# A change to a kernel

A Trainium2 kernel in raw Bass. Each change is traced through the code before it is run; then its result is given, and at the end why.

## The inputs

From the reference program:

~~~python
D_MODEL = 1024
BATCH = 1
SEQ = 512
DEPTH = 2
GRID_W = 64
CTX_LEN = 256
HEAD_DIM = 64
N_HEADS = D_MODEL // HEAD_DIM
A_HEADS = 3 * N_HEADS // 8
A_KV = 2
B_HEADS = N_HEADS // 4
C_HEADS = N_HEADS - A_HEADS - B_HEADS
C_KV = 2
MIX_WIDTH = N_HEADS * HEAD_DIM
WINDOW = 128
A_BLOCK = 128
NA_KH = 8
NA_KW = 16
NA_QCOLS = 16
NA_SLAB = NA_QCOLS + NA_KW
C_BLOCK = 128
FFN_HIDDEN = ((8 * D_MODEL + 3 * 256 - 1) // (3 * 256)) * 256
ROPE_THETA = 10000.0
EPS = 1e-6
NEG_INF = -1e30
_IN_WIDTHS = (A_HEADS * HEAD_DIM, A_KV * HEAD_DIM, A_KV * HEAD_DIM,
              B_HEADS * HEAD_DIM, B_HEADS * HEAD_DIM, B_HEADS * HEAD_DIM,
              C_HEADS * HEAD_DIM, C_KV * HEAD_DIM, C_KV * HEAD_DIM)
IN_WIDTH = sum(_IN_WIDTHS)
IN_SPLIT_POINTS = tuple(int(v) for v in np.cumsum(_IN_WIDTHS)[:-1])
kernel_name = 'hymba_style_diffusion_hybrid_block'
_drawn_inputs = setup_inputs
def setup_inputs(seed: int = 0) -> dict:
    key = jax.random.key(seed)
    ks = jax.random.split(key, 17)
    f32 = jnp.float32
    def nrm(k, shape, s):
        return jax.random.normal(k, shape, f32) * s
    return {
        'x': nrm(ks[0], (BATCH, SEQ, D_MODEL), 1.0),
        'c': nrm(ks[1], (BATCH, D_MODEL), 1.0),
        'ctx': nrm(ks[2], (BATCH, CTX_LEN, D_MODEL), 1.0),
        'c_ctx': nrm(ks[3], (D_MODEL,), 1.0),
        'w_mod': nrm(ks[4], (DEPTH, D_MODEL, 6 * D_MODEL), 0.5 * D_MODEL ** -0.5),
        'b_mod': nrm(ks[5], (DEPTH, 6 * D_MODEL), 0.01),
        'norm_attn': 1.0 + nrm(ks[6], (DEPTH, D_MODEL), 0.01),
        'norm_ffn': 1.0 + nrm(ks[7], (DEPTH, D_MODEL), 0.01),
        'w_in': nrm(ks[8], (DEPTH, D_MODEL, IN_WIDTH), D_MODEL ** -0.5),
        'qk_norm': 1.0 + nrm(ks[9], (DEPTH, 6, HEAD_DIM), 0.01),
        'sink': nrm(ks[10], (DEPTH, A_HEADS), 0.5),
        'rpb': nrm(ks[11], (DEPTH, B_HEADS, 2 * NA_KH - 1, 2 * NA_KW - 1), 0.1),
        'w_out': nrm(ks[12], (DEPTH, MIX_WIDTH, D_MODEL), MIX_WIDTH ** -0.5),
        'w_gate': nrm(ks[13], (DEPTH, D_MODEL, FFN_HIDDEN), D_MODEL ** -0.5),
        'w_up': nrm(ks[14], (DEPTH, D_MODEL, FFN_HIDDEN), D_MODEL ** -0.5),
        'w_down': nrm(ks[15], (DEPTH, FFN_HIDDEN, D_MODEL), FFN_HIDDEN ** -0.5),
    }
def setup_inputs(seed=0):
    import zlib
    import numpy as np
    out = dict(_drawn_inputs(seed))
    spreads = {}
    factors = {'b_mod': 4.519, 'norm_attn': 8.0, 'norm_ffn': 8.0, 'qk_norm': 8.0, 'sink': 8.0, 'rpb': 8.0}
    for name, (base, spread) in spreads.items():
        noise = np.random.default_rng([zlib.crc32(name.encode()), seed]).standard_normal(out[name].shape)
        drawn = base * np.exp(spread * noise) if base else spread * noise
        out[name] = __import__('jax').numpy.asarray(drawn.astype(out[name].dtype))
    for name, factor in factors.items():
        out[name] = (out[name] * factor).astype(out[name].dtype)
    return out
~~~

## The kernel

This version passes the check below. Parts that the changes do not touch are left out, as marked.

~~~python
from contextlib import ExitStack
import numpy as np
import concourse.bass as bass
from concourse import mybir
F32 = mybir.dt.float32
I32 = mybir.dt.int32
F32R = mybir.dt.float32r
F16 = mybir.dt.float16
BF16 = mybir.dt.bfloat16
ALU = mybir.AluOpType
ACT = mybir.ActivationFunctionType
AX_X = mybir.AxisListType.X
P = 128
D = 1024
KT = D // P
LAT, CTX = 512, 256
TOK = LAT + CTX
DEPTH = 2
GRID_W, ROWS = 64, 8
HD = 64
FT = 22
CHUNKS = [8, 8, 6]
# ... lines 23 to 28 left out
N_MOD = 6 * KT
# ... lines 30 to 34 left out
ATTN_MOD = [(0, m) for m in range(MOD_FIRST, FFN_GATE)]
LATE = ([(0, m, 2, 2) for m in range(FFN_GATE, N_MOD, 2)] + [(1, m, 2, 2) for m in range(0, MOD_FIRST, 2)]
# ... lines 37 to 117 left out
    before = [p for p in STEPS[:g] if p["layer"] == s["layer"]][-2:]
# ... lines 119 to 121 left out
    return sum(what(s) for s in STEPS[:g])
# ... lines 123 to 151 left out
def trunk(nc, x, c, ctx, c_ctx, w_mod, b_mod, norm_attn, norm_ffn, w_in, qk_norm, sink, rpb, w_out,
# ... lines 153 to 155 left out
    with ExitStack() as stack:
        at = [(nc.sbuf_base + 63) // 64 * 64]
        def place(name, shape, dt, where=None):
            size = (2 if dt in (F16, BF16) else 4) * int(np.prod(shape[1:]))
            addr = at[0] if where is None else where
            if where is None:
                at[0] += (size + 63) // 64 * 64
            return nc.alloc_sbuf_tensor_at(name, shape, dt, offset=addr)
        def sem(name):
            return stack.enter_context(nc.semaphore(name))
        x_t = place("x_t", [P, KT, TOK], F32)
        raw_w = [place(f"raw_w{i}", [P, 8, P], F32) for i in range(2)]
        split_w = [place(f"split_w{i}", [P, 2, 8, P], F32R) for i in range(2)]
# ... lines 169 to 172 left out
        ones16 = place("ones16", [P, P], BF16)
# ... lines 174 to 183 left out
        score_scale = place("score_scale", [P, 3, DEPTH * 3], F32)
        v_max = place("v_max", [P, DEPTH * 4, 2], F32)
        v_scale = place("v_scale", [P, DEPTH * 4, 2], F32)
        act_scale = place("act_scale", [P, DEPTH, 3], F32)
        act_bound = place("act_bound", [P, 4 * KT], F32)
# ... lines 189 to 194 stand in the diff
        fold = place("fold", [4, 2], F32)
        inv_tok = [place(f"inv_tok{i}", [P, 12], F32) for i in range(2)]
        root_tok = [place(f"root_tok{i}", [P, 12], F32) for i in range(2)]
        sinks = place("sinks", [P, DEPTH * 6], F32)
        mod = place("mod", [P, DEPTH, N_MOD, 2], F32)
        gain = place("gain", [P, DEPTH, 2, KT, 2], F32)
        norm_at = at[0]
# ... lines 202 to 215 left out
        b0 = at[0]
        v = place("v", [P, 64 * 128], F16)
        ks = place("ks", [P, 8, 2, TOK], F16)
        qs = place("qs", [P, 16, TOK], F16)
        window32 = place("window32", [P, 2, P], F32, b0 + 45056)
        inv_row = [place(f"inv_row{i}", [12, P], F32, b0 + 46080 + i * 512) for i in range(2)]
        for i, where in enumerate((a0, b0 + 24576, b0 + 47104, b0)):
# ... lines 223 to 229 stand in the diff
        q_raw = [place(f"q_raw{i}", [P, TOK], F32, c0 + 10240 + i * 3072) for i in range(2)]
        q_sin = place("q_sin", [P, LAT], F32, c0 + 16384)
        q_split = [place(f"q_split{i}", [P, 2, TOK], F16, c0 + 18432 + i * 3072) for i in range(2)]
        scaled = [place(f"scaled{i}", [P, TOK], F32, c0 + 16384 + i * 3072) for i in range(2)]
        scaled_ffn = [place(f"scaled_ffn{i}", [P, TOK], F32, c0 + 8192 + i * 3072) for i in range(2)]
        mod_rows = place("mod_rows", [2, MOD_FIRST * P], F32, c0 + 2048)
        mod_chunk = [place(f"mod_chunk{i}", [P, 8, 2 * P], F32, b0 + 49152 + i * 8192) for i in range(2)]
# ... lines 237 to 242 stand in the diff
        pair_w = [place(f"pair_w{i}", [P, 2, 2, 8, P], F16, where)
                  for i, where in enumerate((b0 + 30720, b0 + 39936, a0 + 24576, a0 + 32768))]
# ... lines 245 to 249 left out
        acc = [stack.enter_context(nc.psum_tensor(f"acc{i}", [P, 1024], F32)) for i in range(2)]
        side = stack.enter_context(nc.psum_tensor("side", [P, 1024], F32))
# ... lines 252 to 259 left out
        raw_in = [sem(f"raw_in{i}") for i in range(2)]
# ... lines 261 to 273 left out
        filled, zeros_set = sem("filled"), sem("zeros_set")
        pair_in = [sem(f"pair_in{i}") for i in range(4)]
# ... lines 276 to 281 stand in the diff
        masks_ready, sinks_ready = sem("masks_ready"), sem("sinks_ready")
        scale_step, rows_ready, scale_ps, scale_ready = sem("scale_step"), sem("rows_ready"), sem("scale_ps"), sem("scale_ready")
# ... lines 284 to 303 left out
        silu_done, prod_done, hid_hi, hid_lo = sem("silu_done"), sem("prod_done"), sem("hid_hi"), sem("hid_lo")
# ... lines 305 to 310 left out
        def u_out(l):
            return u_in(l) + 16 + (len(ATTN_MOD) if l == 0 else 0)
        def u_gate(l, ch):
            return u_out(l) + KT + sum(2 * n + KT for n in CHUNKS[:ch])
        def u_down(l, ch):
            return u_gate(l, ch) + 2 * CHUNKS[ch]
        def u_pair(l, f, s):
            ch = sum(f >= sum(CHUNKS[:c + 1]) for c in range(len(CHUNKS)))
            return u_gate(l, ch) + 2 * (f - sum(CHUNKS[:ch])) + s
        ring = []
        for ll in range(DEPTH):
# ... lines 322 to 329 stand in the diff
        def freed(u):
            r = ring_of[u]
            return ring[r - 2][0] + 1 if r >= 2 else None
        def width(l):
            return TOK if l < DEPTH - 1 else LAT
        def parts(w):
            return [(0, 0, LAT), (1, LAT, TOK)][:1 if w == LAT else 2]
# ... lines 337 to 347 left out
        def _(sp):
# ... lines 349 to 356 left out
            def load_in(l, j):
                u = u_in(l) + j
                for half in range(2):
                    c_ = QKV[j][3][half]
                    sp.dma_start(raw_w[u % 2][:, :, 64 * half:64 * half + 64],
                                 w_in[l, :, c_:c_ + 64].rearrange("(k p) n -> p k n", p=P)
                                 ).then_inc(raw_in[u % 2], 16)
# ... lines 364 to 372 left out
            sp.dma_start(sinks[:, :], bass.AP(sink.tensor, 0, [[0, P], [1, DEPTH * 6]])).then_inc(consts_in, 16)
# ... lines 374 to 377 left out
            sp.dma_start(bias_dram.rearrange("a (b c) -> a b c", c=64), zeros[0:n_rows, :, :].broadcast_to((n_rows, 12, 64))).then_inc(zero_in, 16)
            def load_mod(n):
                ll, m = ATTN_MOD[n]
                u = u_mod(n)
                sp.wait_ge(split_ready, u - 1)
                sp.dma_start(raw_w[u % 2][:, :, :], w_mod[ll, :, P * m:P * m + P].rearrange("(k p) n -> p k n", p=P)
                             ).then_inc(raw_in[u % 2], 16)
# ... lines 385 to 424 left out
            for l in range(DEPTH):
                def load_out(j):
                    u = u_out(l) + j
                    sp.wait_ge(split_ready, ring_of[u] - 1)
                    for half in range(2):
                        rows = raw_w[u % 2][64 * half:64 * half + 64]
                        for k0, n, r0, step in ((0, 3, 192 * half, 64), (3, 2, 384 + 64 * half, 128), (5, 3, 640 + 192 * half, 64)):
                            src = bass.AP(w_out.tensor, (l * D + r0) * D + P * j, [[D, 64], [step * D, n], [1, P]])
                            sp.dma_start(rows[:, k0:k0 + n, :], src).then_inc(raw_in[u % 2], 16)
                for j in range(16):
# ... lines 435 to 440 stand in the diff
                        sp.dma_start(bass.AP(bias_dram.tensor, 1, [[768, n_rows], [49, 16], [1, 31]]),
                                     bass.AP(rpb.tensor, 0, [[31, n_rows], [0, 16], [1, 31]])).then_inc(bias_rows_in, 16)
# ... lines 443 to 468 left out
                sp.wait_ge(unit_done, u_in(l) + 16)
# ... lines 470 to 484 left out
                def load_pair(f):
                    if f < 2:
                        sp.wait_ge(ot_ps, l * KT + 1)
                    elif f < 4:
                        sp.wait_ge(unit_done, u_out(l) + KT)
                    else:
                        sp.wait_ge(pair_ready, 2 * (l * FT + f - 1))
                    for s, w in enumerate((w_gate, w_up)):
# ... lines 493 to 503 stand in the diff
                        load_pair(j - 2)
                for ch, n in enumerate(CHUNKS):
# ... lines 506 to 515 stand in the diff
            sp.wait_ge(out_in, 64)
        @block.gpsimd
        def _(pool):
            pool.memset(ones[:, :], 1.0).then_inc(filled, 1)
            pool.memset(eps[:, :], EPS).then_inc(filled, 1)
            pool.memset(ones16[:, :], 1.0).then_inc(filled, 1)
            pool.memset(zeros[:, :, :], 0.0).then_inc(zeros_set, 1)
            def split(u, n):
                slot = u % 2
                pool.wait_ge(raw_in[slot], landed(u))
                if freed(u):
                    pool.wait_ge(unit_done, freed(u))
                pool.tensor_scalar(split_w[slot][:, 0, 0:n, :], raw_w[slot][:, 0:n, :], 1.0, 0.0,
                                   ALU.mult, ALU.add).then_inc(hi_w, 1)
                pool.wait_ge(hi_w, ring_of[u] + 1)
                pool.tensor_tensor(split_w[slot][:, 1, 0:n, :], raw_w[slot][:, 0:n, :],
                                   split_w[slot][:, 0, 0:n, :].bitcast(F32), ALU.subtract).then_inc(split_ready, 1)
            for l in range(DEPTH):
                def rope_cos(j):
# ... lines 535 to 541 left out
                    pool.tensor_tensor(q_raw[qi % 2][:, 0:LAT], q_n[i % 2][:, :], cos[:, :], ALU.mult).then_inc(q_cos_ready, 1)
# ... lines 543 to 553 left out
                def bias_tables(h, i):
                    if h == 0 and i == 0:
# ... lines 556 to 558 left out
                        pool.wait_ge(unit_done, u_in(l) + 16)
                    if i == 0:
                        pool.tensor_scalar(wide[:, h, :, :], wide[:, h, :, :], score_scale[:, 1, 3 * l + 1:3 * l + 2], 0.0,
                                           ALU.mult, ALU.add).then_inc(bias_x8, 1)
# ... lines 563 to 574 left out
                def take_output(k):
# ... lines 576 to 586 left out
                    if s["local"]:
                        pool.tensor_tensor(o[:, 0:4, s["o"]:s["o"] + HD], o_sum[gk % 2][:, :, :], r, ALU.mult).then_inc(o_ready, 1)
                    else:
                        pool.tensor_tensor(o[:, 4:6, s["o"]:s["o"] + 2 * HD].rearrange("p t (h d) -> p t h d", h=2),
                                           o_sum[gk % 2][:, :, :].rearrange("p (t h) d -> p t h d", h=2),
                                           r.rearrange("p (t h) d -> p t h d", h=2), ALU.mult).then_inc(o_ready, 1)
# ... lines 593 to 615 left out
                def split_pair(f, s):
                    n = 2 * (l * FT + f) + s
                    raw, w = pair_raw[home(f)][:, s, :, :], pair_w[home(f)]
                    pool.wait_ge(weight_hi, n + 1)
                    pool.tensor_scalar(raw, raw, weight_scale[:, 1, 2 * f + s:2 * f + s + 1], 0.0, ALU.mult, ALU.add
                                       ).then_inc(weight_mul, 1)
                    pool.wait_ge(weight_mul, n + 1)
                    pool.tensor_tensor(w[:, s, 1, :, :], raw, w[:, s, 0, :, :], ALU.subtract).then_inc(pair_ready, 1)
                for j in range(1 + l, KT):
                    split(u_out(l) + j, 8)
                split_pair(0, 0)
# ... lines 627 to 646 stand in the diff
            pe.wait_ge(ident_in, 16)
            pe.transpose(small[:, 0:P], rows_v[:, :], ident[:, :])
            pe.transpose(small[:, P:P + N_ROWS], rows_c[:, :], ident[0:N_ROWS, 0:N_ROWS]).then_inc(vec_ps, 1)
# ... lines 650 to 658 left out
            pe.transpose(side[:, 0:N_ROWS], rows_s[:, :], ident[0:N_ROWS, 0:N_ROWS]).then_inc(scale_ps, 1)
# ... lines 660 to 670 left out
            def modulation(n):
# ... lines 672 to 681 left out
                pe.wait_ge(split_ready, ring_of[u] + 1)
# ... lines 683 to 686 left out
                mm.then_inc(unit_done, 1)
# ... lines 688 to 724 left out
            def dense_tile(slot, weights, k, n, moving, w, wait_low=None):
# ... lines 726 to 732 left out
                if k == n - 1:
                    mm.then_inc(unit_done, 1)
            def dense(slot, weights, n, moving, w, each_k=None):
                for k in range(n):
                    if each_k:
                        each_k(k)
                    dense_tile(slot, weights, k, n, moving, w)
# ... lines 740 to 746 left out
            def sum_weights(l, f):
# ... lines 748 to 752 left out
                    pe.wait_ge(filled, 3)
                if f == 0:
# ... lines 755 to 760 stand in the diff
                    pe.wait_ge(vec_ready, 1)
                    first_modulations(0)
# ... lines 763 to 944 left out
                for j in range(KT):
                    u = u_out(l) + j
                    pe.wait_ge(split_ready, ring_of[u] + 1)
# ... lines 948 to 952 left out
                    if j == 0:
                        pe.wait_ge(bound_step, 3 * (l + 1))
                        pe.matmul(mod_ps[:, 2:3], ones[:, :], act_scale[:, l, 0:1], start=True, stop=True).then_inc(bound_ps, 1)
# ... lines 956 to 959 left out
                for ch, n in enumerate(CHUNKS):
                    f0 = sum(CHUNKS[:ch])
                    pe.wait_ge(resid, 32 * l + KT * (ch + 1) - 1)
                    def late_modulation(i):
                        pe.wait_ge(mod_step, sum(LATE_STEPS[:i + 1]))
# ... lines 965 to 973 left out
                    def gate_up(f):
                        n = l * FT + f
                        for s, drained in ((0, silu_done), (1, prod_done)):
# ... lines 977 to 979 left out
                            if s == 1:
                                pe.wait_ge(resid, 32 * l + KT * (ch + 1))
# ... lines 982 to 986 left out
                    for f in range(f0, f0 + n):
                        if f == 0:
                            pe.wait_ge(pair_ready, 2 * (l * FT + 1))
                            if l:
                                pe.wait_ge(silu_done, l * FT)
                                pe.wait_ge(prod_done, l * FT)
                            pe.wait_ge(resid, 32 * l + KT)
                            dense_pair([pair_w[home(0)][:, s, :, :, :] for s in range(2)], act16, width(l), act_tile, act_tile_low)
                        else:
# ... lines 996 to 1001 stand in the diff
                    def hidden_tile(k):
                        if k in (0, n - 1):
                            pe.wait_ge(hid_lo, l * FT + f0 + (n - 1 if k == 0 else n))
                    def last_down(k):
# ... lines 1006 to 1016 stand in the diff
                pe.wait_ge(resid, 32 * DEPTH)
                if t >= 2:
                    pe.wait_ge(y_act if t % 2 == 0 else y_dve, t // 2)
                for k in range(KT):
                    mm = pe.transpose(acc[t % 2][:, P * k:P * k + P], x_t[:, k, P * t:P * t + P], ident[:, :])
                mm.then_inc(y_ps, 1)
        @block.scalar
        def _(sc):
# ... lines 1025 to 1037 left out
            for k in range(0, KT, 2):
                sc.wait_ge(xt_ps, k + 1)
                sc.activation(x_t[:, k, :], acc[0][:, 0:TOK], ACT.Copy).then_inc(xt_act, 1)
            def squares(nu, w, ready, between=None):
                for k in range(KT):
                    if between:
                        between(k)
                    ready(k)
                    if k == 0:
                        if nu % 2:
                            sc.wait_ge(q_normed, N_QK * (nu // 2 + 1))
                        elif nu:
                            sc.wait_ge(scaled_ready, nu * KT)
                    elif k >= 3:
                        sc.wait_ge(ssq_part, nu * N_ADD + k - 2)
                    elif nu % 2:
                        sc.wait_ge(q_ssq, N_QK * (nu // 2 + 1))
                    elif nu:
                        sc.wait_ge(ssq_done, nu)
                    dst = sq[k % 2] if k else inv
                    sc.activation(dst[:, 0:w], x_t[:, k, 0:w], ACT.Square).then_inc(sq_ready, 1)
# ... lines 1059 to 1074 left out
            for l in range(DEPTH):
                def ready(k, l=l):
# ... lines 1077 to 1079 left out
                            sc.wait_ge(filled, 2)
                    else:
                        sc.wait_ge(resid, 32 * l - KT + k + 1)
# ... lines 1083 to 1089 stand in the diff
                    sc.activation(mod_rows[:, 512 * i:512 * i + 512], src, ACT.Copy).then_inc(mod_rows_ready, 1)
                if l == 0:
                    take_rows(0)
# ... lines 1093 to 1106 left out
                def take_row(j):
# ... lines 1108 to 1114 left out
                    sc.activation(inv_row[i % 2][0:n, :], mod_ps[0:n, 32:32 + P], ACT.Copy).then_inc(q_row, 1)
# ... lines 1116 to 1124 left out
                def round_high(j):
# ... lines 1126 to 1132 left out
                    sc.activation(q_split[i % 2][:, 0, 0:w], q_raw[i % 2][:, 0:w], ACT.Copy).then_inc(t_hi, 1)
                for j in range(16):
                    take_root(j - 1)
                    swap_halves(j - 3)
                    if j < 16:
                        kind, t, _, _ = QKV[j]
                        slot = (u_in(l) + j) % 2
                        raw = raw_q[j % 3]
                        w = TOK if kind[0] != "q" else width(l)
                        sc.wait_ge(unit_done, u_in(l) + j + 1)
# ... lines 1143 to 1167 left out
                def softmax(g):
# ... lines 1169 to 1174 left out
                    sc.activation(prob[g % 3][:, 1 - s["sink"]:1 + n], src, ACT.Exp, bias=stat[:, 1, i:i + 1],
                                  scale=score_scale[:, 0, gi:gi + 1], accum_out=stat[:, 2, i:i + 1]).then_inc(exps, 1)
                def take_modulation(n):
                    ps = turned_at[BANK_AT["m", n] % 3]
                    if n < len(ATTN_MOD):
                        sc.wait_ge(unit_done, u_mod(n) + 1)
                    if n:
                        ll, m = ATTN_MOD[n - 1]
# ... lines 1183 to 1185 left out
                    if n < len(ATTN_MOD):
                        sc.activation(mod_row[n % 2][:, :], ps[0:4, 0:P], ACT.Copy).then_inc(mod_row_ready, 1)
                def turned_high(g):
# ... lines 1189 to 1191 left out
                    for c, (a, b) in enumerate(s["chunks"], upto(g, n_chunks)):
                        sc.wait_ge(prob_ps, c + 1)
                        sc.activation(prob_t[g % 4][:, 0, a:b], turned_at[BANK_AT["p", c] % 3][:, 0:b - a], ACT.Copy).then_inc(prob_hi, 1)
# ... lines 1195 to 1221 left out
                def square_pair(f):
                    loads = sum(home(p) == home(f) for p in range(f + 1)) + l * sum(home(p) == home(f) for p in range(FT))
                    for s in range(2):
                        sc.wait_ge(pair_in[home(f)], 32 * loads)
                        if l or f or s:
                            sc.wait_ge(weight_sq, 2 * (l * FT + f) + s)
                        sc.activation(squares_out[:, :], pair_raw[home(f)][:, s, :, :].rearrange("p k n -> p (k n)"), ACT.Square,
                                      accum_out=weight_sum[:, 2 * f + s:2 * f + s + 1]).then_inc(weight_sq, 1)
                def round_pair(f):
                    sc.wait_ge(weight_scaled, l * FT + f + 1)
                    if f >= 4:
                        sc.wait_ge(unit_done, u_pair(l, f - 2, 1) + 1)
                    elif f >= 2:
                        sc.wait_ge(unit_done, u_out(l) + KT)
# ... lines 1236 to 1241 stand in the diff
                    if k in (4, 5):
                        round_pair(k - 4)
                squares(2 * l + 1, w, lambda k: sc.wait_ge(resid, 32 * l + k + 1), first_pairs)
                take_norm_root(2 * l + 1, w)
                shifted(2 * l + 1, l, w)
                def late_chunk(i, part):
                    for h, (which, half) in enumerate(LATE_HALVES):
                        if which != i or half != part:
                            continue
                        ll, m = LATE[i][0], LATE[i][1] + 2 * half
                        if h >= 2:
                            sc.wait_ge(mod_half, h - 1)
                        sc.dma_start(mod_chunk[h % 2][:, :, :],
                                     w_mod[ll, :, P * m:P * (m + 2)].rearrange("(k p) n -> p k n", p=P)
                                     ).then_inc(mod_chunk_in[h % 2], 16)
                for ch, n in enumerate(CHUNKS):
                    f0 = sum(CHUNKS[:ch])
# ... lines 1259 to 1264 stand in the diff
                        sc.activation(silu_g[:, 0:w], acc[0][:, 0:w], ACT.Silu, scale=weight_scale[:, 2, 2 * f:2 * f + 1]
                                      ).then_inc(silu_done, 1)
                        if l == 0 and f in LATE_AT:
                            late_chunk(LATE_AT.index(f), 1)
                        sc.wait_ge(prod_done, l * FT + f + 1)
# ... lines 1270 to 1275 stand in the diff
        @block.vector
        def _(ve):
            def power_of_two(x):
                return ve.tensor_scalar(x.bitcast(I32), x.bitcast(I32), 0x7F800000, None, ALU.bitwise_and)
            ve.wait_ge(vec_ps, 1)
            ve.tensor_copy(vecs[:, :], small[:, 0:P + N_ROWS]).then_inc(vec_ready, 1)
            ve.tensor_reduce(row_max[0:N_ROWS, 0:1], rows_c[:, :], AX_X, ALU.max, apply_absolute_value=True).then_inc(scale_step, 1)
# ... lines 1283 to 1285 left out
            ve.tensor_scalar(row_max[0:N_ROWS, 1:2], row_max[0:N_ROWS, 0:1], 2.0 ** -11, 2.0 ** -30, ALU.mult, ALU.max).then_inc(scale_step, 1)
            ve.wait_ge(scale_step, 3)
            ve.reciprocal(row_max[0:N_ROWS, 2:3], row_max[0:N_ROWS, 1:2]).then_inc(scale_step, 1)
            ve.wait_ge(scale_step, 4)
            ve.wait_ge(filled, 2)
            ve.tensor_scalar(rows_s[:, :], ones[0:N_ROWS, :], row_max[0:N_ROWS, 2:3], None, ALU.mult).then_inc(rows_ready, 1)
            for k in range(1, KT, 2):
                ve.wait_ge(xt_ps, k + 1)
                ve.tensor_copy(x_t[:, k, :], acc[1][:, 0:TOK]).then_inc(xt_dve, 1)
            ve.wait_ge(scale_ps, 1)
            ve.tensor_copy(q_scale[:, :], side[:, 0:N_ROWS]).then_inc(scale_ready, 1)
            def modulations(i):
# ... lines 1298 to 1305 left out
                ve.scalar_tensor_tensor(out=gain[:, 0, 0, k0:k1, :], in0=mod[:, 0, KT + k0:KT + k1, :], scalar=1.0, in1=g,
                                        op0=ALU.add, op1=ALU.mult).then_inc(gain_ready, 1)
                ve.wait_ge(gain_ready, i + 1)
            def gains(l, which):
                m0, n = KT * (1 + 3 * which), 1 if (l, which) == (1, 1) else 2
                g = vecs[:, 64 * l + 48 + KT * which:64 * l + 56 + KT * which].rearrange("p (m a) -> p m a", a=1).broadcast_to((P, KT, n))
                ve.scalar_tensor_tensor(out=gain[:, l, which, :, 0:n], in0=mod[:, l, m0:m0 + KT, 0:n], scalar=1.0, in1=g,
                                        op0=ALU.add, op1=ALU.mult).then_inc(gain_ready, 1)
# ... lines 1314 to 1347 left out
            def normed(nu, l, w):
# ... lines 1349 to 1358 left out
                def lo(k):
                    ve.wait_ge(h_hi, nu * KT + k + 1)
                    for b, a0_, a1_ in parts(w):
                        high = rounded[:, 0, k, a0_:a1_]
# ... lines 1363 to 1382 left out
            def residual(slot, xk, l, gate_tile, w):
                for b, a0_, a1_ in parts(w):
                    i = ve.scalar_tensor_tensor(out=xk[:, a0_:a1_], in0=acc[slot][:, a0_:a1_], scalar=gate_tile[:, b:b + 1],
                                                in1=xk[:, a0_:a1_], op0=ALU.mult, op1=ALU.add)
                i.then_inc(resid, 1)
            for l in range(DEPTH):
# ... lines 1389 to 1419 left out
                def norm_tile(j):
# ... lines 1421 to 1430 left out
                    raw = raw_q[j % 3]
# ... lines 1432 to 1516 left out
                def turned_low(g):
                    s = STEPS[g]
                    for c, (a, b) in enumerate(s["chunks"], upto(g, n_chunks)):
                        ve.wait_ge(prob_hi, c + 1)
                        ve.tensor_tensor(prob_t[g % 4][:, 1, a:b], turned_at[BANK_AT["p", c] % 3][:, 0:b - a], prob_t[g % 4][:, 0, a:b],
                                         ALU.subtract).then_inc(prob_lo, 1)
                def sum_outputs(k):
# ... lines 1524 to 1526 left out
                    ve.reciprocal(stat[:, 3, i:i + 4], stat[:, 2, i:i + 4]).then_inc(r_denom, 1)
# ... lines 1528 to 1560 left out
                ve.tensor_reduce(act_scale[:, l, 0:1], act_bound[:, 0:2 * nb * KT], AX_X, ALU.add).then_inc(bound_step, 1)
                def scale_activations():
                    ve.wait_ge(bound_ps, l + 1)
                    back, scale = act_scale[:, l, 1:2], act_scale[:, l, 2:3]
                    ve.tensor_scalar(act_bound[:, 0:1].bitcast(I32), mod_ps[:, 2:3].bitcast(I32), 24, 23, ALU.logical_shift_right,
                                     ALU.logical_shift_left).then_inc(act_scaled, 1)
                    ve.wait_ge(act_scaled, 5 * l + 1)
                    ve.tensor_scalar(back, act_bound[:, 0:1], 2.0 ** 50, 2.0 ** -63, ALU.mult, ALU.max).then_inc(act_scaled, 1)
                    ve.wait_ge(act_scaled, 5 * l + 2)
                    ve.reciprocal(scale, back).then_inc(act_scaled, 1)
                    ve.wait_ge(act_scaled, 5 * l + 3)
                    ve.tensor_scalar(ffn_gain, ffn_gain, scale, None, ALU.mult).then_inc(act_scaled, 1)
                    ve.tensor_scalar(ffn_shift, ffn_shift, scale, None, ALU.mult).then_inc(act_scaled, 1)
                def scale_weights(f):
                    n, cols = l * FT + f, slice(2 * f, 2 * f + 2)
                    ve.wait_ge(weight_ps, n + 1)
                    ve.tensor_scalar(weight_bits[:, :].bitcast(I32), mod_ps[:, 0:2].bitcast(I32), 24, 23, ALU.logical_shift_right,
                                     ALU.logical_shift_left).then_inc(scale_bits, 1)
                    ve.wait_ge(scale_bits, n + 1)
                    ve.tensor_scalar(weight_scale[:, 0, cols], weight_bits[:, :], 2.0 ** 50, 2.0 ** -63, ALU.mult, ALU.max
                                     ).then_inc(scale_back, 1)
# ... lines 1582 to 1587 stand in the diff
                    if m in (3, 4):
                        i = ve.scalar_tensor_tensor(out=act[:, 1, m, 0:LAT].rearrange("p (r c) -> p c r", r=ROWS),
                                                    in0=(side, acc[1])[m % 2][:, 0:LAT].rearrange("p (c r) -> p c r", r=ROWS), scalar=vs,
                                                    in1=act[:, 0, m, 0:LAT].rearrange("p (r c) -> p c r", r=ROWS).bitcast(F32),
                                                    op0=ALU.mult, op1=ALU.subtract)
# ... lines 1593 to 1599 left out
                for j in range(KT):
                    ve.wait_ge(unit_done, u_out(l) + j + 1)
# ... lines 1602 to 1610 left out
                for ch, n in enumerate(CHUNKS):
                    f0 = sum(CHUNKS[:ch])
                    def product(f):
                        n = l * FT + f
                        if n:
# ... lines 1616 to 1628 stand in the diff
                        ve.tensor_tensor(mod[:, ll, m:m + tiles, 0:streams], small[:, 0:4].rearrange("p (a b) -> p a b", b=streams),
                                         vecs[:, 64 * ll + m:64 * ll + m + tiles].rearrange("p (m a) -> p m a", a=1
                                                                                            ).broadcast_to((P, tiles, streams)),
                                         ALU.add).then_inc(mod_late, 1)
                    def late_modulation(i):
# ... lines 1634 to 1636 left out
                        for h, (which, half) in enumerate(LATE_HALVES):
# ... lines 1638 to 1640 left out
                            for k in range(KT):
                                for b in range(streams):
# ... lines 1643 to 1650 left out
                                    else:
                                        s = ve.scalar_tensor_tensor(**kw, in1=kw["out"], op0=ALU.mult, op1=ALU.add)
                                    s.then_inc(mod_step, 1)
                            ve.wait_ge(mod_step, step + 1)
# ... lines 1655 to 1660 stand in the diff
                            late_modulation(LATE_AT.index(f))
                    if l == 0 and ch == 0:
                        ve.wait_ge(mod_late, N_LATE_GATE)
# ... lines 1664 to 1670 stand in the diff
                                add_late(len(LATE) - 3 + j // 2)
                            if j == 4:
                                ve.wait_ge(mod_late, len(LATE))
                                gains(1, 0)
                                gains(1, 1)
# ... lines 1676 to 1682 stand in the diff
N_ROWS = 2 * KT + DEPTH * 6
N_VECS = 4 + 3 * DEPTH
# ... lines 1685 to 1722 left out
~~~

## The check

Each version is built for the chip and then run in the instruction-level simulator with its race detector on. The run must end, and the outputs must be finite and agree with the reference within bounds. A version can fail by a data race, a semaphore race, a deadlock, NaN or inf, wrong values, a read of memory that it has not written, or a refusal by the build. The simulator fills memory that was never written with NaN and refuses most reads of bytes that still belong to an earlier tile.

## Change 1, to the kernel above

~~~diff
--- before.py
+++ after.py
@@ -189,6 +189,13 @@
         weight_sum = place("weight_sum", [P, 2 * FT], F32)
         weight_bits = place("weight_bits", [P, 2], F32)
         weight_scale = place("weight_scale", [P, 3, 2 * FT], F32)
+        prod_scale = place("prod_scale", [P, FT], F32)
+        hid_scale = place("hid_scale", [P, FT], F32)
+        hid_share = place("hid_share", [P, 8], F32)
+        hid_top = place("hid_top", [P, 2], F32)
+        down_sum = place("down_sum", [P, 4], F32)
+        down_scale = place("down_scale", [P, 3], F32)
+        down_gate = place("down_gate", [P, 4, 2], F32)
         vecs = place("vecs", [P, P + N_ROWS], F32)
         silu_c = place("silu_c", [P, 2 * KT], F32)
         silu4 = place("silu4", [P, KT, 4], F32R)
@@ -223,7 +230,7 @@
             mod_start[i] = place(f"mod_start{i}", [P, 8, 4 * P], F32, where)
         c0 = at[0]
         o = place("o", [P, 6, D], F32)
-        hidden = place("hidden", [P, 2, 8, TOK], F32R, b0)
+        hidden = place("hidden", [P, 2, 8, TOK], F16, b0)
         tokens = place("tokens", [P, 6, D], F32, b0)
         raw_q = [place(f"raw_q{i}", [P, TOK], F32, (c0, c0 + 3072, b0 + 40960)[i]) for i in range(3)]
         q_n = [place(f"q_n{i}", [P, LAT], F32, c0 + 6144 + i * 2048) for i in range(2)]
@@ -237,6 +244,9 @@
         mod_acc = [place(f"mod_acc{i}", [P, 4 * P], F32, c0 + 6144 + i * 2048) for i in range(2)]
         silu_g = place("silu_g", [P, TOK], F32, c0)
         prod = place("prod", [P, TOK], F32, c0 + 3072)
+        down_raw = [place(f"down_raw{i}", [P, 8, P], F32, b0 + 24576 + 4096 * i) for i in range(2)] + raw_w
+        down_w = [place(f"down_w{i}", [P, 2, 8, P], F16, b0 + 32768 + 4096 * i) for i in range(4)]
+        squares_down = place("squares_down", [P, 8 * P], BF16, norm_at + 2 * 4 * TOK)
         squares_out = place("squares_out", [P, 8 * P], BF16, c0 + 22528)
         pair_raw = [place(f"pair_raw{i}", [P, 2, 8, P], F32, where)
                     for i, where in enumerate((b0, b0 + 15360, a0 + 40960, c0 + 14336))]
@@ -276,6 +286,10 @@
         weight_sq, weight_ps, scale_bits, weight_scaled = sem("weight_sq"), sem("weight_ps"), sem("scale_bits"), sem("weight_scaled")
         weight_hi, weight_mul, pair_ready = sem("weight_hi"), sem("weight_mul"), sem("pair_ready")
         scale_back = sem("scale_back")
+        hid_scaled, hid_step = sem("hid_scaled"), sem("hid_step")
+        down_in = [sem(f"down_in{i}") for i in range(4)]
+        down_sq, down_ps, down_bits, down_step = sem("down_sq"), sem("down_ps"), sem("down_bits"), sem("down_step")
+        down_scaled, down_hi, down_ready = sem("down_scaled"), sem("down_hi"), sem("down_ready")
         bound_step, bound_ps, act_scaled = sem("bound_step"), sem("bound_ps"), sem("act_scaled")
         hi_w, split_ready, unit_done = sem("hi_w"), sem("split_ready"), sem("unit_done")
         vec_ps, vec_ready, silu_c_ready = sem("vec_ps"), sem("vec_ready"), sem("silu_c_ready")
@@ -322,8 +336,11 @@
             ring += [(u_in(ll) + j, 2) for j in range(16)]
             ring += [(u_mod(n), 1) for n in range(len(ATTN_MOD) if ll == 0 else 0)]
             ring += [(u_out(ll) + j, 6) for j in range(KT)]
-            ring += [(u_down(ll, ch) + j, 1) for ch in range(len(CHUNKS)) for j in range(KT)]
         ring_of = {u: r for r, (u, _) in enumerate(ring)}
+        def n_down(l, ch, j):
+            return (l * len(CHUNKS) + ch) * KT + j
+        def u_of_down(r):
+            return u_down(r // (len(CHUNKS) * KT), r // KT % len(CHUNKS)) + r % KT
         def landed(u):
             r = ring_of[u]
             return 16 * sum(loads for _, loads in ring[r % 2:r + 1:2])
@@ -435,6 +452,8 @@
                     u = u_in(l) + j
                     if u >= 2:
                         sp.wait_ge(split_ready, ring_of[u] - 1)
+                        if l and j < 2:
+                            sp.wait_ge(down_ready, n_down(l - 1, len(CHUNKS) - 1, KT - 2 + u % 2) + 1)
                         load_in(l, j)
                     if u == 2:
                         sp.wait_ge(zero_in, 16)
@@ -493,11 +512,15 @@
                         sp.dma_start(pair_raw[home(f)][:, s, :, :],
                                      w[l, :, f * P:f * P + P].rearrange("(k p) n -> p k n", p=P)).then_inc(pair_in[home(f)], 16)
                 def load_down(ch, j):
-                    u, n, f0 = u_down(l, ch) + j, CHUNKS[ch], sum(CHUNKS[:ch])
-                    sp.wait_ge(split_ready, ring_of[u] - 1)
-                    sp.dma_start(raw_w[u % 2][:, 0:n, :],
+                    r, n, f0 = n_down(l, ch, j), CHUNKS[ch], sum(CHUNKS[:ch])
+                    if r >= 4:
+                        sp.wait_ge(down_ready, r - 3)
+                    if ch == 0 and j == 0:
+                        sp.wait_ge(split_ready, ring_of[u_out(l) + KT - 1] + 1)
+                        sp.wait_ge(unit_done, u_pair(l, 1, 1) + 1)
+                    sp.dma_start(down_raw[r % 4][:, 0:n, :],
                                  w_down[l, f0 * P:(f0 + n) * P, P * j:P * j + P].rearrange("(k p) n -> p k n", p=P)
-                                 ).then_inc(raw_in[u % 2], 16)
+                                 ).then_inc(down_in[r % 4], 16)
                 for j in range(0 if l == 0 else 2, KT):
                     load_out(j)
                     if j in (2, 3):
@@ -506,10 +529,15 @@
                     f0 = sum(CHUNKS[:ch])
                     for f in range(f0 + 2, f0 + n):
                         load_pair(f)
-                    for j in range(KT):
+                        if f == f0 + n - 2:
+                            for j in range(3):
+                                load_down(ch, j)
+                    load_down(ch, 3)
+                    if f0 + n < FT:
+                        load_pair(f0 + n)
+                        load_pair(f0 + n + 1)
+                    for j in range(4, KT):
                         load_down(ch, j)
-                        if j < 2 and f0 + n < FT:
-                            load_pair(f0 + n + j)
             for t in range(4):
                 sp.wait_ge(y_act if t % 2 == 0 else y_dve, t // 2 + 1)
                 sp.dma_start(out[0, P * t:P * t + P, :], tokens[:, t, :]).then_inc(out_in, 16)
@@ -627,20 +655,23 @@
                 split_pair(0, 1)
                 split_pair(1, 0)
                 split_pair(1, 1)
+                def split_down(ch, j):
+                    r, n = n_down(l, ch, j), CHUNKS[ch]
+                    pool.wait_ge(down_hi, r + 1)
+                    pool.tensor_tensor(down_w[r % 4][:, 1, 0:n, :], down_raw[r % 4][:, 0:n, :], down_w[r % 4][:, 0, 0:n, :],
+                                       ALU.subtract).then_inc(down_ready, 1)
                 for ch, n in enumerate(CHUNKS):
                     f0 = sum(CHUNKS[:ch])
                     for f in range(f0 + 2, f0 + n):
                         split_pair(f, 0)
                         split_pair(f, 1)
-                    for j in range(KT):
-                        split(u_down(l, ch) + j, n)
-                        if f0 + n == FT:
-                            continue
-                        if j == 0:
-                            split_pair(f0 + n, 0)
-                            split_pair(f0 + n, 1)
-                        if j in (1, 2):
-                            split_pair(f0 + n + 1, j - 1)
+                    split_down(ch, 0)
+                    for j in range(1, KT):
+                        if f0 + n < FT and j in (1, 2):
+                            split_pair(f0 + n + j - 1, 0)
+                        split_down(ch, j)
+                        if f0 + n < FT and j in (1, 2):
+                            split_pair(f0 + n + j - 1, 1)
         @block.tensor
         def _(pe):
             pe.wait_ge(vecs_in, N_VECS * 16)
@@ -755,6 +786,12 @@
                     pe.wait_ge(act_scaled, 5 * l + 1)
                 high = weight_sum[:, 2 * f:2 * f + 2].bitcast(BF16)[:, 1:4:2]
                 pe.matmul(mod_ps[:, 0:2], ones16[:, :], high, start=True, stop=True).then_inc(weight_ps, 1)
+            def sum_down(r):
+                pe.wait_ge(down_sq, r + 1)
+                if r:
+                    pe.wait_ge(down_bits, r)
+                high = down_sum[:, r % 4:r % 4 + 1].bitcast(BF16)[:, 1:2]
+                pe.matmul(side[:, 0:1], ones16[:, :], high, start=True, stop=True).then_inc(down_ps, 1)
             for l in range(DEPTH):
                 if l == 0:
                     pe.wait_ge(silu_c_ready, 1)
@@ -996,6 +1033,8 @@
                             gate_up(f)
                         if f + 2 < FT:
                             sum_weights(l, f + 2)
+                        if f >= f0 + n - 3:
+                            sum_down(n_down(l, ch, f - (f0 + n - 3)))
                         if l == 0 and f - 2 in LATE_AT:
                             late_modulation(LATE_AT.index(f - 2))
                     pe.wait_ge(silu_done, l * FT + f0 + n)
@@ -1006,11 +1045,16 @@
                         if k == n - 1:
                             sum_first_squares(2 * l + 2, TOK)
                     for j in range(KT):
-                        u = u_down(l, ch) + j
-                        pe.wait_ge(split_ready, ring_of[u] + 1)
+                        r = n_down(l, ch, j)
+                        pe.wait_ge(down_ready, r + 1)
                         pe.wait_ge(resid, 32 * l + KT * (ch + 1) + j - 1)
+                        def down_tile(k):
+                            if j == 0:
+                                hidden_tile(k)
+                            if k == n - 1 and j + 3 < KT:
+                                sum_down(r + 3)
                         last = l < DEPTH - 1 and ch == len(CHUNKS) - 1 and j == KT - 1
-                        dense(u % 2, split_w[u % 2], n, hidden, width(l), last_down if last else hidden_tile)
+                        dense(u_of_down(r) % 2, down_w[r % 4], n, hidden, width(l), last_down if last else down_tile)
                         if l == 0 and ch == len(CHUNKS) - 1 and j in (1, 3):
                             late_modulation(len(LATE) - 2 + j // 2)
             for t in range(4):
@@ -1083,7 +1127,7 @@
                 if l == 0:
                     sc.wait_ge(filled, 2)
                 sc.activation(root_first[:, :], eps[:, 0:1], ACT.Sqrt)
-                squares(2 * l, TOK, ready)
+                squares(2 * l, TOK, ready, last_downs if l else None)
                 def take_rows(i):
                     sc.wait_ge(mod_start_done, i + 1)
                     src = acc[1][0:2, 512:1024] if i == 1 else small[0:2, :]
@@ -1236,6 +1280,24 @@
                     for s in range(2):
                         sc.activation(pair_w[home(f)][:, s, 0, :, :], pair_raw[home(f)][:, s, :, :], ACT.Copy,
                                       scale=weight_scale[:, 1, 2 * f + s:2 * f + s + 1]).then_inc(weight_hi, 1)
+                def square_down(ch, j, l=l):
+                    r, n = n_down(l, ch, j), CHUNKS[ch]
+                    sc.wait_ge(down_in[r % 4], 16 * (r // 4 + 1))
+                    if r:
+                        sc.wait_ge(down_sq, r)
+                    sc.activation(squares_down[:, 0:n * P], down_raw[r % 4][:, 0:n, :].rearrange("p k n -> p (k n)"), ACT.Square,
+                                  accum_out=down_sum[:, r % 4:r % 4 + 1]).then_inc(down_sq, 1)
+                def round_down(ch, j, l=l):
+                    r, n = n_down(l, ch, j), CHUNKS[ch]
+                    sc.wait_ge(down_scaled, r + 1)
+                    if r >= 4:
+                        sc.wait_ge(unit_done, u_of_down(r - 4) + 1)
+                    sc.activation(down_w[r % 4][:, 0, 0:n, :], down_raw[r % 4][:, 0:n, :], ACT.Copy).then_inc(down_hi, 1)
+                def last_downs(k):
+                    if k >= 1 and k + 2 < KT:
+                        round_down(len(CHUNKS) - 1, k + 2)
+                    if k + 3 < KT:
+                        square_down(len(CHUNKS) - 1, k + 3)
                 def first_pairs(k):
                     if k in (1, 2):
                         square_pair(k - 1)
@@ -1259,6 +1321,8 @@
                     for f in range(f0, f0 + n):
                         if f + 2 < FT:
                             square_pair(f + 2)
+                        if f >= f0 + n - 3:
+                            square_down(ch, f - (f0 + n - 3))
                         if l == 0 and f in LATE_AT:
                             late_chunk(LATE_AT.index(f), 0)
                         sc.wait_ge(unit_done, u_pair(l, f, 0) + 1)
@@ -1270,6 +1334,12 @@
                         sc.activation(hidden[:, 0, f - f0, 0:w], prod[:, 0:w], ACT.Copy).then_inc(hid_hi, 1)
                         if f + 2 < FT:
                             round_pair(f + 2)
+                        if f >= f0 + n - 3:
+                            round_down(ch, f - (f0 + n - 3))
+                    if ch < len(CHUNKS) - 1 or l == DEPTH - 1:
+                        for j in range(3, KT):
+                            square_down(ch, j)
+                            round_down(ch, j)
             for t in range(0, 4, 2):
                 sc.wait_ge(y_ps, t + 1)
                 sc.activation(tokens[:, t, :], acc[0][:, :], ACT.Copy).then_inc(y_act, 1)
@@ -1582,6 +1652,41 @@
                     ve.wait_ge(scale_back, n + 1)
                     ve.tensor_scalar(weight_scale[:, 2, cols], weight_scale[:, 0, cols], act_scale[:, l, 1:2], None, ALU.mult)
                     ve.reciprocal(weight_scale[:, 1, cols], weight_scale[:, 0, cols]).then_inc(weight_scaled, 1)
+                    ve.wait_ge(weight_scaled, n + 1)
+                    ve.tensor_scalar(prod_scale[:, f:f + 1], weight_scale[:, 1, 2 * f:2 * f + 1], act_scale[:, l, 2:3], 2.0 ** -43,
+                                     ALU.mult, ALU.mult)
+                    ve.scalar_tensor_tensor(out=hid_scale[:, f:f + 1], in0=weight_scale[:, 2, 2 * f:2 * f + 1], scalar=2.0 ** 43,
+                                            in1=weight_scale[:, 2, 2 * f + 1:2 * f + 2], op0=ALU.mult, op1=ALU.mult
+                                            ).then_inc(hid_scaled, 1)
+                def share_hidden(ch):
+                    f0, n, i = sum(CHUNKS[:ch]), CHUNKS[ch], l * len(CHUNKS) + ch
+                    rho = hid_scale[:, f0:f0 + n]
+                    ve.wait_ge(hid_scaled, l * FT + f0 + n)
+                    ve.tensor_scalar(rho, rho, 2.0 ** -100, None, ALU.max).then_inc(hid_step, 1)
+                    ve.wait_ge(hid_step, 4 * i + 1)
+                    ve.tensor_reduce(hid_top[:, 0:1], rho, AX_X, ALU.max).then_inc(hid_step, 1)
+                    ve.wait_ge(hid_step, 4 * i + 2)
+                    ve.reciprocal(hid_top[:, 1:2], hid_top[:, 0:1]).then_inc(hid_step, 1)
+                    ve.wait_ge(hid_step, 4 * i + 3)
+                    ve.tensor_scalar(hid_share[:, 0:n], rho, hid_top[:, 1:2], None, ALU.mult).then_inc(hid_step, 1)
+                def scale_down(ch, j):
+                    r, n = n_down(l, ch, j), CHUNKS[ch]
+                    ve.wait_ge(down_ps, r + 1)
+                    ve.tensor_scalar(down_scale[:, 0:1].bitcast(I32), side[:, 0:1].bitcast(I32), 24, 23, ALU.logical_shift_right,
+                                     ALU.logical_shift_left).then_inc(down_bits, 1)
+                    ve.wait_ge(down_bits, r + 1)
+                    ve.tensor_scalar(down_scale[:, 1:2], down_scale[:, 0:1], 2.0 ** 50, 2.0 ** -63, ALU.mult, ALU.max
+                                     ).then_inc(down_step, 1)
+                    ve.wait_ge(down_step, 2 * r + 1)
+                    ve.tensor_scalar(down_gate[:, r % 4, 0:len(parts(w))], mod[:, l, 5 * KT + j, 0:len(parts(w))], down_scale[:, 1:2], hid_top[:, 0:1],
+                                     ALU.mult, ALU.mult)
+                    ve.reciprocal(down_scale[:, 2:3], down_scale[:, 1:2]).then_inc(down_step, 1)
+                    ve.wait_ge(down_step, 2 * r + 2)
+                    ve.wait_ge(hid_step, 4 * (l * len(CHUNKS) + ch + 1))
+                    raw = down_raw[r % 4][:, 0:n, :]
+                    ve.scalar_tensor_tensor(out=raw, in0=raw, scalar=down_scale[:, 2:3],
+                                            in1=hid_share[:, 0:n].rearrange("p (k a) -> p k a", a=1).broadcast_to((P, n, P)),
+                                            op0=ALU.mult, op1=ALU.mult).then_inc(down_scaled, 1)
                 for m in range(KT):
                     vs = v_scale[:, 4 * l + O_V[m], 1:2]
                     ve.wait_ge(ot_hi, l * KT + m + 1)
@@ -1616,13 +1721,13 @@
                             ve.wait_ge(hid_lo, n)
                         ve.wait_ge(unit_done, u_pair(l, f, 1) + 1)
                         ve.wait_ge(silu_done, n + 1)
-                        ve.scalar_tensor_tensor(out=prod[:, 0:w], in0=acc[1][:, 0:w], scalar=weight_scale[:, 2, 2 * f + 1:2 * f + 2],
+                        ve.scalar_tensor_tensor(out=prod[:, 0:w], in0=acc[1][:, 0:w], scalar=prod_scale[:, f:f + 1],
                                                 in1=silu_g[:, 0:w], op0=ALU.mult, op1=ALU.mult).then_inc(prod_done, 1)
                         if f + 2 < FT:
                             scale_weights(f + 2)
                         ve.wait_ge(hid_hi, n + 1)
                         ve.tensor_tensor(hidden[:, 1, f - f0, 0:w], prod[:, 0:w],
-                                         hidden[:, 0, f - f0, 0:w].bitcast(F32), ALU.subtract).then_inc(hid_lo, 1)
+                                         hidden[:, 0, f - f0, 0:w], ALU.subtract).then_inc(hid_lo, 1)
                     def add_late(i):
                         ll, m, tiles, streams = LATE[i]
                         ve.wait_ge(mod_sum, i + 1)
@@ -1655,6 +1760,10 @@
                             ve.sem_inc(mod_half, 1)
                     for f in range(f0, f0 + n):
                         product(f)
+                        if f == f0 + n - 3:
+                            share_hidden(ch)
+                        if f >= f0 + n - 3:
+                            scale_down(ch, f - (f0 + n - 3))
                         if l == 0 and f - 2 in LATE_AT:
                             add_late(LATE_AT.index(f - 2))
                         if l == 0 and f in LATE_AT:
@@ -1664,7 +1773,9 @@
                     if ch == len(CHUNKS) - 1 and l < DEPTH - 1:
                         for j in range(KT):
                             ve.wait_ge(unit_done, u_down(l, ch) + j + 1)
-                            residual(j % 2, x_t[:, j, :], l, mod[:, l, 5 * KT + j, :], w)
+                            residual(j % 2, x_t[:, j, :], l, down_gate[:, n_down(l, ch, j) % 4, :], w)
+                            if j + 3 < KT:
+                                scale_down(ch, j + 3)
                             if 1 <= j < KT - 1:
                                 add_square(2 * l + 2, j, w)
                             if j in (2, 4):
@@ -1676,7 +1787,9 @@
                         continue
                     for j in range(KT):
                         ve.wait_ge(unit_done, u_down(l, ch) + j + 1)
-                        residual(j % 2, x_t[:, j, :], l, mod[:, l, 5 * KT + j, :], w)
+                        residual(j % 2, x_t[:, j, :], l, down_gate[:, n_down(l, ch, j) % 4, :], w)
+                        if j + 3 < KT:
+                            scale_down(ch, j + 3)
             for t in range(1, 4, 2):
                 ve.wait_ge(y_ps, t + 1)
                 ve.tensor_copy(tokens[:, t, :], acc[1][:, :]).then_inc(y_dve, 1)
~~~

### Trace

1. The hunks in order.
- New SBUF tiles: `prod_scale`, `hid_scale`, `hid_share`, `hid_top`, `down_sum`, `down_scale`, `down_gate`.
- `hidden` becomes F16 at b0, so 2*8*768*2 = 24576 bytes. `down_raw` has two slots at b0+24576 and b0+28672, plus `raw_w`. `down_w` has four 4096-byte slots from b0+32768. `squares_down` is at norm_at+6144.
- New semaphores. The ring loses its down units; `n_down` and `u_of_down` are added.
- SP: `load_in` of layer 1 waits on `down_ready`; `load_down` is rewritten; load order changes.
- Pool: `split_down` replaces `split`. PE: `sum_down` writes `side[:, 0:1]`; the down matmuls read `down_w`.
- ScalarE: `square_down`, `round_down`, `last_downs`. VectorE: `prod_scale`, `share_hidden`, `scale_down`, F16 low part, gate from `down_gate`.

2. Layout. `down_raw0` covers b0+24576..28672, `down_raw1` ..32768, `down_w` 32768..49152. `mod_chunk` starts at b0+49152, so it touches neither. `pair_w` tiles are 2*2*8*128*2 = 8192 bytes: b0+30720..38912, b0+39936..48128, a0+24576, a0+32768. `pair_raw` tiles are 8192 bytes: b0..8192, b0+15360..23552, a0+40960, c0+14336. Thus `down_raw1` and `down_w0..3` overlay `pair_w0` and `pair_w1`. Does `home(f)` return to 0 and 1 late? The function `home` is left out. The old `hidden` in F32R covered b0..b0+49152, which contained pair homes 0 and 1 entirely, so those homes can only serve f = 0 and 1, as `load_pair` confirms: f<2 waits on `ot_ps`, and f<4 on `unit_done` of the out projection.

3. Is `pair_w0/1` read by PE before `down_raw1` is loaded? `load_down(0,0)` waits `unit_done >= u_pair(l,1,1)+1`, so gate and up of f=1 are finished. It runs before j=1, in SP order. The same wait covers `down_w`, written after that load. The hidden write for f=0 at b0 lands on `pair_raw0`; `hid_hi` follows `prod_done` of f=0, after `unit_done` of pair 0, whose split has read `pair_raw0`. Slot k of half 0 takes 1536 bytes; half 1 starts at b0+12288, and slot (1,k) is at 12288+1536k. `pair_raw1` is b0+15360..23552. Low tile of f=0 is 12288..13824, clear of it. High tiles reach 12288. Low tile of f=1 is 13824..15360, clear; f=2 starts at 15360, after pair 1 was used. The 15360 placement fits.

4. `raw_w` as `down_raw[2:4]`. For r=2 in layer 0, `split_ready >= ring_of[u_out(l)+7]+1` puts all out splits done, so raw_w is free. For layer 1, r=24: r%4 = 0, and chunk 0 j=0 repeats the waits. Sizes: r = 24 waits `down_ready >= 21`. Good. In reverse, layer 1's `load_in` for j<2 waits `down_ready >= n_down(0,2,6+u%2)+1` = 16+6+1 = 23 or 24. r=22 has slot 2 = raw_w0, r=23 slot 3 = raw_w1. u%2 = 0 uses raw_w0, matching. In-order pool makes `down_ready` monotone, and the split reads raw_w last after ScalarE's round. Closed.

5. Ring after removal. `ring_of` has parity per `raw_w[u % 2]` and `landed(u)` sums over r%2, so r and u must agree in parity. The layer 0 count is 16+len(ATTN_MOD)+8. u_in(1) = u_down(0,2)+8, so layer 0's units after out are 2*22+24 = 68, even; removing 24 leaves parity alone. For layer 1 the first in units wait `split_ready >= ring_of[u]-1`, i.e. the unit two back, an out unit. `freed(u)` of the first in unit of layer 1 is the out unit's unit_done; `split_w` is no longer used by down. Good.

6. Slots of `acc`. `dense(u_of_down(r) % 2, ...)`. u_down(l,ch)+j parity: u_gate(l,0) = u_out+8, chunks add 2n+8, all even. The residual uses `j % 2`, so u_out must be even as in the passing `dense(u % 2, ...)`. `u_of_down` for r=24: l=1, r//8%3=0, j=0. For r=8: ch=1. Correct.

7. Operand dtypes. PE: `hidden` F16 moving and `down_w` F16 stationary; the pair path already uses F16. `dense_tile` has left-out lines, though it takes `weights[...]` with k; `split_w` [P,2,8,P] and `down_w` [P,2,8,P] share the index shape. `sum_down` uses a BF16 view of an F32 column, as `sum_weights` does; [:, 1:2] of the bitcast column is its high half.

8. PSUM `side[:, 0:1]`. `side` is [P,1024] F32, two banks. Who else uses bank 0 of side? The attention output in `(side, acc[1])[m % 2]` is finished earlier. `sum_first_squares(2*l+2)`, the square sums of norms, may use `side`; these lines are left out. In `last_down`, `sum_first_squares` runs at k==n-1 of j=7, whereas the last `sum_down` is issued at j=4. `scale_down(2,7)` on VectorE reads side after residual j=4. PE's j=7 waits `resid >= 32l + 24 + 6`, i.e. residual of j=5 at least (resid count 8*(ch+1)+6). Residual j=5 is issued after `scale_down(2,7)` on VectorE, whose side read is complete since `down_bits` was awaited. So the overwrite is ordered by `resid`.

9. Does PE write `side` while another engine accesses that bank? `squares` for norm 2l+1 precede the chunks. In layer 0, late modulation uses `small`. `sum_down(r)` waits `down_bits >= r`, so the prior read finished. For the first use r=0, PE reaches f=5 after `gate_up`, which needed act built from the norm. The race detector also needs norm readers of `side` ordered; act tiles are needed by PE, which come after. Closed on visible lines.

10. Deadlock walk, chunk 0, n=8, f=5,6,7 with j=0,1,2. ScalarE at f=5: `square_pair(7)`, `square_down(0,0)` needs `down_in[0]`. SP issues load_down(0,0..2) when f == f0+n-2 = 6 in `range(2,8)`, after `load_pair(6)`, before `load_pair(7)`. `load_pair(6)` needs `pair_ready >= 2*5`, i.e. pair 4 split. `load_down` needs unit_done of pair 1. Then `load_pair(7)` needs pair 5 split; ScalarE at f=5 first does `square_pair(7)`: pair 5 was rounded in iteration 3. Fine.
PE: iteration f=5 does `sum_weights(7)`, then `sum_down(0)`. VectorE: `product(5)` includes `scale_weights(7)`, then `share_hidden(0)` waits `hid_scaled >= 8`, met since f=7 scaled at product(5). Then `scale_down(0,0)`. ScalarE round_down(0,0) comes after round_pair(7), f=5. Fine.

11. Chunk 0 tail. `load_down(0,3)`: r=3 has no wait. `load_pair(8)` waits `pair_ready >= 2*7` (pair 6). `load_pair(9)` needs pair 7. `load_down(0,4)` needs `down_ready >= 1`. ScalarE at f=6: `square_pair(8)`, home frees: pair_raw of the four, alternating 2 and 3 by step 2's reasoning, needs pair 6 split, done after round_pair(6) at f=4. At f=7: square_pair(9) needs pair 7 split, rounded at f=5. Pool order: split_pair 7, then split_down(0,0) (needs hi r=0, rounded f=5), then split_pair(8,0) (weight_hi at f=6: round_pair(8) before round_down(0,1)), split_down(0,1), split_pair(8,1), split_pair(9,0) at f=7, split_down(0,2), split_pair(9,1). All producers run ahead. Then j=3..7.
ScalarE j=3: `square_down` needs down_in[3]; round needs `down_scaled >= 4`. VectorE does scale_down(0,3) after residual j=0, which needs `unit_done` of down 0. PE issues `sum_down(3)` at j=0's k==n-1, after `hidden_tile`; it waits `down_sq >= 4`, ScalarE provides it after round_down(0,2). Fine. PE j=1 needs down_ready 2. Round_down(0,4) waits unit_done down 0. No cycle. SP load of r=4 waits down_ready 1, r=7 waits 4.

12. Last of chunk 2, n=6: f=19,20,21; `load_down` at f=20; `round_pair` absent for f+2>=22. With layer 0 ch 2 the j>=3 work lies in `last_downs`: k=0 squares j=3; k=1 rounds 3, squares 4; k=4 rounds 6, squares 7; k=5 rounds 7. `between(k)` precedes `ready(k)`, where ready waits `resid` of k+1. Round j=3 (k=1) needs scale_down(3) after residual 0, and ready(0) awaits residual 0. Round j=7 at k=5 needs residual 4 and unit_done of r-4 = down 3. PE at j needs down_ready j; round j occurs at k=j-2, after ready(j-3), residual j-3. Sequence waits inside squares: `ssq_part` k-2 at k>=3, from `add_square` on VectorE. At k=5: ssq_part needs add_square count 3, that is j=1,2,3; VectorE reaches residual 3 fine. At k=4 ScalarE wait is count 2. Does `add_square(2l+2, j)` wait `sq_ready` for j? VectorE at j=1 waits for the square of k=1, which ScalarE issues after round_down(3), square_down(4), ready(1) = residual 1. `scale_down(4)` precedes `add_square(1)`. Its `down_ps` needs square_down(4), in `between(1)`, preceding. And round 3 needs scale_down(3), issued after residual 0. At VectorE j=2: residual 2 needs PE down 2, ready; scale_down(5) needs square_down(5) in between(2); ScalarE gets there after square k=1. PE sum_down(r+3) for j=2 sits at the last k. Before it, unit_done for down 2 comes only after it (`each_k(k)` precedes `dense_tile`): needs down_sq(5) in between(2), which needs round_down(4) first, needing scale_down(4) (after residual 1) and unit_done down 0. Square k=1 waits `ssq_done` (l=1: nu=2), met by `sum_first_squares` or earlier norm? `nu` even, k=1: `elif nu: wait ssq_done >= nu`, earlier norms' count. Fine. k=0 waits `scaled_ready >= nu*KT` earlier. No cycle.

13. `squares(2*l, TOK, ready, last_downs if l else None)`: the call at l=1 executes `last_downs` from which loop trip? It is defined in iteration l=0, after the call; at l=1 the name still holds l=0's closure, with `l=l` defaults bound in `square_down`/`round_down` at l=0. `last_downs` looks those names up in the enclosing scope at call time, when l=1 redefinitions have not run. So r = 16+j. Right. In l=0 the name is not evaluated.

14. `squares_down` at norm_at+6144, 2048 bytes, under the norm scratch (`sq`, `inv`, lines left out). `squares(2,...)` writes `sq[k % 2]` and `inv` during the very stretch when `square_down(2,4..7)` writes it. Does norm_at+2*4*TOK coincide with one of them? The offset is two TOK rows of F32, so the third 3072-byte object; with `sq[0]`, `sq[1]`, `inv` candidates. The placement lines 202 to 215 are left out, so which tile is there cannot be settled. The author's offset, skipping two tiles, is consistent with avoiding `sq` pairs, and the third may be a tile idle until later. `ssq` partials or the norm root are possible occupants; nothing printed decides it.

15. Same-engine dependence on VectorE. `scale_weights`: after `weight_scaled >= n+1`, `prod_scale` reads column 1 (reciprocal done) and `hid_scale` reads `weight_scale[:, 2, ...]`, written by the tensor_scalar just before the reciprocal without its own increment. The Vector queue is strict FIFO, so the later op's completion covers it. `down_gate` is written without an increment, with the reciprocal next incrementing `down_step`, and `down_step >= 2r+2` awaited: covers it. `prod_scale` is read in product(f) two trips later, and its successor `hid_scaled` is awaited in `share_hidden` only at the end. For f=0 it is read after `unit_done` and `silu_done` waits, with other instructions in between. Does anything order prod_scale(f) write before product(f) read? `scale_weights(f)` occurs in product(f-2), followed by a wait on `hid_hi` n+1 and the low subtract incrementing `hid_lo`. product(f-1) or later waits `hid_lo >= n`; the low subtract of f-2 came after the write in FIFO, so product(f-1)'s wait covers it. For f=0,1 the scalings precede norm work with its own waits, in `normed`.

16. `prod_scale` for l=0, f=0: it reads `act_scale[:, l, 2:3]`, the reciprocal with `act_scaled >= 5l+3` awaited in `scale_activations`. Is `scale_activations` before scale_weights(0)? PE's `sum_weights` f=0 waits `act_scaled >= 5l+1` only, and weight_scale 2 already uses act_scale 1, written at 5l+2, on the same queue; the callee order is VectorE's own. Scale is awaited at 5l+3 by itself before its use. Closed.

17. `hid_top[:, 0:1]` in `scale_down` gate: share_hidden awaits hid_step 4i+2, and hid_step 4(i+1) is awaited in scale_down before hid_share. Is WAR met on `hid_share` and `hid_top` between chunks? Same queue, and down_scaled of the last slice is awaited elsewhere: `residual` waits for unit_done of down 7, downstream of it. Closed. WAR on `down_gate[r % 4]`: residual of r-4 precedes scale_down(r), read then write in order; resid and unit_done chains via PE cover it: scale_down(j+3) overwrites slot of j-1, whose residual completes before PE j+1... in scale_down the waits on `down_ps` r=j+3, issued at PE's step j after `resid >= j-1` residual count 8(ch+1)+j-1. With resid starting at 8 after out, the count means residuals 0..j-2 done. So residual j-1 is not proven finished by that wait. Does another wait cover it? unit_done for j is awaited before residual j; PE j waits resid for j-2. Residual j-1 reads `down_gate[(j-1)%4]`, then VectorE runs residual j and several scale ops, and `down_bits`/`down_step` waits: these ops come after residual j-1 in the strict FIFO, so their completion implies it. `down_step >= 2r+1` awaited right before the write. Closed.

18. Values. True hidden = silu * up * w2_up. `prod` = acc1 * (weight_scale1_gate * act_scale2 * 2^-43) * silu; `weight_scale[2]` is back-scale weight*act and `weight_scale1*act_scale2` its inverse, for the gate column. So prod = true * 1/(back_g * back_u) * 2^-43. `hid_scale` = back_g*back_u*2^43. Product is true. Share = rho/top; gate times top and down back. Dimensionally exact; reciprocals of powers of two. F16 range: acc_u * silu/back_g * 2^-43: acc products in scaled units are silu/back_g ≈ acc_g, so prod ≈ acc_g*acc_u*2^-43. Bits constant: sum of squares' exponent shifted: (bits >> 24) << 23 halves the exponent field: field e becomes e//2; e = 127+2k gives about 63+k, times 2^50 gives 2^(k-64+50) = norm*2^-14. So scaled weights have norm ≈ 2^14 over all 1024x128, activations at most about that. The matrix entry bound by Cauchy is 2^14*2^14 class = 2^28-30 each; the product up to ≈2^58, times 2^-43 = 2^15. In range.

19. Precision: typical entries. A weight column has norm 2^14/sqrt(128)≈2^10.5, act norm over one token relative to bound at most 2^14ish; acc ≈ 2^10.5*2^14/32 ≈ 2^19.5 or less, prod ≈ 2^-4 or lower, say 2^-8 with looser bound. The F16 low part has subnormal step 2^-24, so error 2^-25 absolute against 2^-8: 2^-17 relative. That is tolerable against high alone. `down_raw*scale*share` with norm 2^14 over the slice is well placed.
The floor `2^-100` on rho: back_g*back_u*2^43. back_w ≈ norm(≈2^6.. sqrt(1024*128)/32 = 11.3)*2^-14 ≈ 2^-10.5; act back ≈ 2^-5; the product 2^-31+43, far above the floor. Share ≤1, a ratio of powers of two. Fine.

20. `down_w` high is ScalarE Copy from scaled `down_raw`, low by Pool subtract F32-F16 to F16, like `split_pair`. WAR on down_w low: Pool waits `down_hi`, whose round waited unit_done r-4; transitive. In `squares_down` ScalarE WAW is awaited by `down_sq >= r`. `down_scale` reuse: within VectorE, `down_scaled` is not awaited before overwriting [2:3], but `down_bits` and `down_step` waits follow in FIFO. `o`, `c0` regions stay untouched. `tokens` at b0, 6*4096 = 24576 bytes, overlays `hidden`, and follows PE's last down through `resid`. Layer 1's `v` and `ks` writes at b0 over `hidden` and `down_w` in-projection: v write follows unit_done of in units, after down 7.

21. Raw_q[2] at b0+40960 and `mod_start` at b0+24576/47104 precede layer 0's chunks. DMA into `down_raw0` at b0+24576 in layer 0 comes after unit_done of pair 1; `qs` starts at b0+16384+24576 = b0+40960, `ks` b0+16384..40960 hold attention data, read earlier. Closed.

22. Weighing. Every traced cycle and slot reuse holds, the scaling algebra cancels, and the `last_downs` closure resolves to layer 0. The riskiest new access is `squares_down` beside the norm scratch, whose neighbours are left out; for the printed ones the riskiest is the DMA over `pair_w`, closed by `sp.wait_ge(unit_done, u_pair(l, 1, 1) + 1)`. The forecast is a pass, with some doubt left on the hidden scratch tile.

Verdict before the run: it passes the check (chance of passing: 73 in 100).

### Result

The version passed the check.

## Why change 1 passed

A near version read memory that it had not written, or went out of bounds:

~~~text
RuntimeError: Attempt to read data for sbuf tensor mod_93 (id: 50) accessed memory that's partially uninitialized
~~~

From that version to this one:

~~~diff
--- before.py
+++ after.py
@@ -1679,5 +1679,5 @@
                                      ).then_inc(down_step, 1)
                     ve.wait_ge(down_step, 2 * r + 1)
-                    ve.tensor_scalar(down_gate[:, r % 4, :], mod[:, l, 5 * KT + j, :], down_scale[:, 1:2], hid_top[:, 0:1],
+                    ve.tensor_scalar(down_gate[:, r % 4, 0:len(parts(w))], mod[:, l, 5 * KT + j, 0:len(parts(w))], down_scale[:, 1:2], hid_top[:, 0:1],
                                      ALU.mult, ALU.mult)
                     ve.reciprocal(down_scale[:, 2:3], down_scale[:, 1:2]).then_inc(down_step, 1)
~~~

It holds because the new gate multiply reads only as many columns of `mod` as the layer uses. `w` is `width(l)`. In layer 1 it is `LAT`, so `parts(w)` has one entry and `len(parts(w))` is 1. In layer 0 it is 2.

`mod` is `[P, DEPTH, N_MOD, 2]`, and in layer 1 the context column of the FFN gate had not been written when the near version read it, as its message and the one differing line show. The `LATE` entries for those tiles are left out. However, `add_late` writes only `0:streams`, and `gains` takes one column for `(l, which) == (1, 1)`.

The near version read `mod[:, l, 5 * KT + j, :]`, both columns, and the simulator reported `mod_93` as `partially uninitialized`. The two versions differ only in that line, so the message ties to it. The tile index it failed at is not named. The rule comes from the check and the message: a read of unwritten SBUF can be refused, even if the result is never used.

The consumer agrees. `residual` takes `gate_tile[:, b:b+1]` for `b` in `parts(w)`, so `down_gate` column 1 is not needed in layer 1. The kernel before the change passed `mod[:, l, 5 * KT + j, :]` only as a slice to `residual`, whose `parts(w)` loop protected it. On a chip the near version's extra column would feed nothing; not run.

The trace in hindsight. The forecast was right, but the riskiest read was not examined. Step 17 follows the reuse of `down_gate` and never asks who writes `mod`'s second column in layer 1, so no step closes the near version's fault. Step 22 named the DMA over `pair_w` as the riskiest printed access.

Step 18 is loose at "the product up to ≈2^58, times 2^-43 = 2^15. In range": the upper end of its own "2^28-30 each" gives 2^60, then 2^17, above F16's range. The passing run shows only that these inputs stay inside it.

Step 14 rested on left-out lines; the pass settles that doubt for the simulator. Step 19's "act back ≈ 2^-5" is a guess, and its "norm(≈2^6.." does not match its own 11.3, which is about 2^3.5; the 2^-10.5 that follows uses the 11.3.

To carry over. When a change turns a per-stream operand into a whole-tile read, check for each layer which columns were written before that read, even if the later consumer ignores the extra ones.
